# A change to a kernel

A Trainium2 kernel in raw Bass. Each change is traced through the code before it is run; then its result is given, and at the end why.

## The inputs

From the reference program:

~~~python
D_MODEL = 1024
BATCH = 1
SEQ = 256
DEPTH = 4
N_MIXERS = 3
BLOCK = 128
N_BUCKETS = 32
MAX_DISTANCE = 128
N_BIAS_CH = 16
DA_HEADS = 8
DA_QK_DIM = 64
DA_V_DIM = 2 * DA_QK_DIM
SB_HEADS = 16
SB_DIM = D_MODEL // SB_HEADS
SW_Q_HEADS = 16
SW_KV_HEADS = 4
SW_DIM = 64
SW_WINDOW = 128
D_FF = 2752
CONV_W = 3
EPS = 1e-6
NEG = -1e30
N_A = (DEPTH + 2) // 3
N_B = (DEPTH + 1) // 3
N_C = DEPTH // 3
DEPTH_2 = 1
PLE_DIM = 256
D_POOL = 512
POOL_WINDOWS = (2, 4, 8, 16)
N_POOL_GROUPS = len(POOL_WINDOWS)
POOL_GROUP = D_POOL // N_POOL_GROUPS
D_ATTN = D_MODEL - D_POOL
N_HEADS = 8
HEAD_DIM = D_ATTN // N_HEADS
MOBA_BLOCK = 256
MOBA_TOPK = 3
Q_CHUNK = 32
NUM_BUCKETS = 32
D_FF_2 = 2816
CONV_WIDTH = 3
D_IN = D_POOL + 3 * D_ATTN
_drawn_inputs = setup_inputs
def setup_inputs(seed=0):
    out = dict(first_inputs(seed))
    for name, value in second_inputs(seed + 1).items():
        if name != "x":
            out[name + "_2"] = value
    return out
def setup_inputs(seed=0):
    import zlib
    import numpy as np
    out = dict(_drawn_inputs(seed))
    spreads = {}
    factors = {'sw_sinks': 4.085, 'conv_b_2': 5.066}
    for name, (base, spread) in spreads.items():
        noise = np.random.default_rng([zlib.crc32(name.encode()), seed]).standard_normal(out[name].shape)
        drawn = base * np.exp(spread * noise) if base else spread * noise
        out[name] = __import__('jax').numpy.asarray(drawn.astype(out[name].dtype))
    for name, factor in factors.items():
        out[name] = (out[name] * factor).astype(out[name].dtype)
    return out
~~~

## The kernel

This version passes the check below. Parts that the changes do not touch are left out, as marked.

~~~python
from contextlib import ExitStack
import numpy as np
import concourse.bass as bass
import concourse.mybir as mybir
from concourse.alu_op_type import AluOpType as ALU
F32 = mybir.dt.float32
F32R = mybir.dt.float32r
ACT = mybir.ActivationFunctionType
P = 128
S = 256
QB = 128
D = 1024
DT = D // P
FT = 22
RING = 3
STD = DT * 2 * P
DOWN = FT * P
GATE = STD + 2 * 2 * P
NEG = -1e30
EPS = 1e-6
CAUSAL = QB + S
NVEC = 383
PARAM = {}
_n = 0
for _name, _width in (("attn_norm", 4 * DT), ("ffn_norm", 4 * DT), ("final_norm", DT),
                      ("mix_pre", DT), ("mix_post", DT), ("ffn_pre", DT), ("ffn_post", DT),
                      ("conv", 4 * FT * 8), ("conv2", FT * 4), ("subln", 2), ("sinks", 8 * 4),
                      ("pool_scale", 4), ("inv_count", 4 * 16)):
    PARAM[_name] = _n
    _n += _width
NPAR = _n
STAGES = []
SIZES = []
for _kind, _count, _width in (
        ("da", 12, STD), ("wo", 4, STD), ("up", FT, STD), ("down", DT, DOWN),
        ("sb", 12, STD), ("wo", 4, STD), ("up", FT, STD), ("down", DT, DOWN),
        ("sw", 6, STD), ("wo", 4, STD), ("up", FT, STD), ("down", DT, DOWN),
        ("da", 12, STD), ("wo", 4, STD), ("up", FT, STD), ("down", DT, DOWN),
        ("mix", 9, STD), ("wo", 4, STD), ("up", FT, STD), ("down", DT, DOWN),
        ("gate", 4, GATE)):
    STAGES.append((_kind, len(SIZES), _count))
    SIZES += [_width] * _count
CHUNKS = len(SIZES)
EXP_AND_LN = 6
WINDOWS = (2, 4, 8, 16)
POOL_STEPS = sum(w.bit_length() - 1 + 4 for w in WINDOWS)
HALF = P // 2
def lambda_init(layer):
    return 0.8 - 0.6 * float(np.exp(-0.3 * layer))
def build(nc, xT, w_std, w_down, w_gate, params, consts, lam, onehot, tables, pT, out):
    ctx = ExitStack()
    with ctx:
        def sb(name, shape, dt=F32):
            return ctx.enter_context(nc.sbuf_tensor(name, shape, dt))
        def sem(name):
            return ctx.enter_context(nc.semaphore(name))
        w_raw = sb("w_raw", [P, RING, DOWN])
        w_hi = sb("w_hi", [P, RING, DOWN], F32R)
        w_lo = sb("w_lo", [P, RING, DOWN], F32R)
        x = sb("x", [P, DT, S])
        h_hi = sb("h_hi", [P, DT, S], F32R)
# ... lines 62 to 67 stand in the diff
        neg_tri, neg_ones = cst[:, 2 * P:3 * P], cst[:, 3 * P:4 * P]
        proj = sb("proj", [P, 5, S])
        vtok = sb("vtok", [P, 2, S])
        tmp = sb("tmp", [P, 12, S])
        sq = sb("sq", [P, 2, 2 * S])
        acc = sb("acc", [P, 2 * S])
        rstd = sb("rstd", [P, S])
        small = sb("small", [P, 2, 5, 4])
        odd = sb("odd", [P, 8])
        wait_mark = sb("wait_mark", [P, 2])
        u_sb = sb("u_sb", [P, 4, S])
        prob = tmp[:, 0:6, :].rearrange("p a b -> p (a b)").rearrange("p (h m c) -> p h m c", h=2, m=2)
        probT = tmp[:, 6:12, :].rearrange("p a b -> p (a b)").rearrange("p (h m c) -> p h m c", h=2, m=2)
        hf = tmp[:, 4:12, :]
        cgate, cval = tmp[:, 0:3, :], tmp[:, 3:6, :]
        banks = [ctx.enter_context(nc.psum_tensor(f"bank{b}", [P, 2 * S], F32)) for b in range(8)]
        pj = banks[0:3]
        val_bank = banks[3:6]
        sc = banks[3:5]
        tp = banks[5:7]
        ov = banks[7]
        arrived = [sem(f"arrived{s}") for s in range(RING)]
        hi_ready = sem("hi_ready")
        lo_ready = sem("lo_ready")
        half_hi = sem("half_hi")
        half_lo = sem("half_lo")
        used = sem("used")
        bank_free = sem("bank_free")
        setup_in = sem("setup_in")
        x_in = [sem(f"x_in{a}") for a in range(2)]
        consts_in = sem("consts_in")
        lam_dots = sem("lam_dots")
        lam_exp = sem("lam_exp")
        tile6_done = sem("tile6_done")
        x_part = sem("x_part")
        x_main = sem("x_main")
        chain_a = sem("chain_a")
        sq_ready = sem("sq_ready")
        acc_done = sem("acc_done")
        x_ready = sem("x_ready")
        stat_done = sem("stat_done")
        rstd_done = sem("rstd_done")
        raw_hi = sem("raw_hi")
        raw_lo = [sem(f"raw_lo{e}") for e in range(2)]
        xg_done = sem("xg_done")
        raw_used = sem("raw_used")
        first_scaled = sem("first_scaled")
        hf_done = sem("hf_done")
        h_hi_done = sem("h_hi_done")
        h_lo_even = sem("h_lo_even")
        h_lo_odd = sem("h_lo_odd")
        conv_init = sem("conv_init")
        conv_part = sem("conv_part")
        gated = sem("gated")
# ... lines 122 to 127 stand in the diff
        dve_step = sem("dve_step")
        nmax_ready = sem("nmax_ready")
        sink_shift = sem("sink_shift")
        exp_done = sem("exp_done")
        probs_done = sem("probs_done")
        trans_done = sem("trans_done")
        probT_done = sem("probT_done")
        pv_done = sem("pv_done")
        head_out = sem("head_out")
        head_sq = sem("head_sq")
        head_stat = sem("head_stat")
        head_rstd = sem("head_rstd")
        head_norm = sem("head_norm")
        mix_hi = sem("mix_hi")
        mix_lo = sem("mix_lo")
        log_done = sem("log_done")
        sp_done = sem("sp_done")
        sp_masked = sem("sp_masked")
        cum_done = sem("cum_done")
        a_exp = sem("a_exp")
        a_masked = sem("a_masked")
        pool_hi = sem("pool_hi")
        pooled = sem("pooled")
        vec_psum = sem("vec_psum")
        vec_sb = sem("vec_sb")
        vec_out = sem("vec_out")
        tab_in = sem("tab_in")
        p_in = sem("p_in")
        p_hi = sem("p_hi")
        p_lo = sem("p_lo")
        sig_done = sem("sig_done")
        out_ready = sem("out_ready")
        stored = sem("stored")
        vec_dram = nc.dram_tensor("vec_dram", (3, 16, NVEC), F32, kind="Internal")
        def param(name, k=0, width=1):
            at = PARAM[name] + k
            return par[:, bass.ds(at, width)] if not isinstance(at, int) else par[:, at:at + width]
        def gain_of(app, k):
            if app >= 8:
                return param(("mix_pre", "ffn_pre")[app - 8], k)
            return param(("attn_norm", "ffn_norm")[app % 2], app // 2 * DT + k)
        def first_scaled_count(ffn, v):
            return 2 * ffn + v + 1
        def raw_count(app, k):
            return (app - 1) * DT + k + 1
        def raw_engine(app, k):
            if app >= 8:
                return int(k not in ((1, 4), (1, 3, 5))[app - 8])
            return int(k >= 6 or (app % 2 and k % 2))
        def raw_lo_count(app, k):
            e = raw_engine(app, k)
            return sum(raw_engine(a, t) == e for a in range(1, app + 1) for t in range(DT if a < app else k + 1))
        first_chunk = [c0 for kind, c0, _ in STAGES if kind in ("da", "sb", "sw", "mix", "up")]
        def slot_of(c0, k):
            return (c0 + k) % RING
        SUMS = {}
        added = parts = 0
        for name, singles in ([("x", False)]
                              + [(f"{k}{l}", k == "down") for l in range(4) for k in ("wo", "down")]
                              + [("final", False), ("wo4", False), ("res_a", False), ("down4", True)]):
            SUMS[name] = (added, parts, len(SUMS))
            added, parts = added + (7 if singles else 5), parts + (8 if singles else 5)
        def is_single(name):
            return name[0:4] == "down"
        def sum_part(name, j):
            if is_single(name):
                return (j, j + 1), (0, S), j % 2
            if j < 3:
                return (2 * j, 2 * j + 2), (0, 2 * S), j % 2
            return (j + 3, j + 4), ((j - 3) * S, (j - 2) * S), 1
        block = ctx.enter_context(nc.Block())
# ... lines 199 to 240 left out
        def _(act):
# ... lines 242 to 306 left out
            def mix_high(half, tile):
                act.wait_ge(pv_done, half + 1)
                act.copy(act_hi[:, tile, :], ov[:, 0:S]).then_inc(mix_hi, 1)
# ... lines 310 to 321 left out
            def head_high(d_half, slot, tile):
                act.wait_ge(head_norm, d_half + 1)
                act.copy(act_hi[:, tile, :], u_sb[:, slot, :]).then_inc(mix_hi, 1)
# ... lines 325 to 349 left out
            for kind, c0, n in STAGES:
                if kind in ("da", "sb", "sw", "mix"):
# ... lines 352 to 372 left out
                    if kind in ("da", "mix"):
# ... lines 374 to 376 left out
                        def group(i, more):
# ... lines 378 to 386 left out
                            if not more and not da:
                                act.wait_ge(used, at + 1)
                                for g in range(4):
                                    bank = pj[slot_of(g0, g // 2 * 2)]
                                    act.mul(act_hi[:, g, :], bank[:, g % 2 * S:g % 2 * S + S],
# ... lines 392 to 488 left out
                    else:
                        def evac_q(c, pair):
                            act.wait_ge(used, c + 1)
                            act.mul(proj[:, 2 * pair:2 * pair + 2, :].rearrange("p a b -> p (a b)"),
# ... lines 493 to 572 left out
                elif kind == "up":
                    convs = 2 if ffn < 4 else 1
                    def half_step(j, c, slot):
# ... lines 576 to 582 left out
                        act.copy(cval[0:HALF, slot, :], cgate[HALF:P, slot, :])
                        act.activation(cgate[0:HALF, slot, :], cgate[0:HALF, slot, :], ACT.Silu).then_inc(gated, 1)
# ... lines 585 to 616 left out
                elif kind == "down":
# ... lines 618 to 640 left out
                    elif layer == 4:
                        act.wait_ge(p_in, 16)
                        act.copy(act_hi[:, 0:2, :], u_sb[:, 0:2, :]).then_inc(p_hi, 1)
# ... lines 644 to 659 left out
        def _(dve):
# ... lines 661 to 667 left out
            def split_lo_halves(c0, layer):
                n = c0 + RING
                for a, wanted, count, signal in ((0, half_hi, layer + 1, half_lo),
                                                 (STD // 2, hi_ready, n + 1, lo_ready)):
                    part = slice(a, a + STD // 2)
# ... lines 673 to 721 left out
            def take_scores(half, s_half, turn, slot, sink):
# ... lines 723 to 725 left out
                for m in range(2):
                    table = (act_hi, act_lo)[m]
# ... lines 728 to 731 left out
                                                        bias, 1.0, NEG * 10,
                                                        ALU.add, ALU.max, small[:, slot, 0, n:n + 1])
                last.then_inc(scores_taken, 1)
                dve.wait_ge(scores_taken, s_half + 1)
                if sink is None:
                    dve.tensor_scalar(small[:, slot, 1, :], small[:, slot, 0, :], -1.0, None, ALU.mult)\
                       .then_inc(nmax_ready, 1)
                else:
                    col = param("sinks", 4 * sink, 4)
                    dve.tensor_tensor(small[:, slot, 0, :], small[:, slot, 0, :], col, ALU.max)\
                       .then_inc(dve_step, 1)
                    steps[0] += 1
                    wait_step()
                    dve.tensor_scalar(small[:, slot, 1, :], small[:, slot, 0, :], -1.0, None, ALU.mult)\
                       .then_inc(nmax_ready, 1)
                    dve.tensor_tensor(small[:, slot, 4, :], col, small[:, slot, 0, :], ALU.subtract)\
                       .then_inc(sink_shift, 1)
            def divide(s_half, slot, sink, base, lam_col=None):
                dve.wait_ge(exp_done, s_half + 1)
                done = 0
                def step(ins):
                    nonlocal done
                    done += 1
                    ins.then_inc(dve_step, 1)
                    dve.wait_ge(dve_step, base + done)
                if sink:
                    step(dve.tensor_tensor(small[:, slot, 2, :], small[:, slot, 2, :], small[:, slot, 4, :], ALU.add))
                step(dve.reciprocal(small[:, slot, 3, :], small[:, slot, 2, :]))
                spans = ((0, QB), (QB, CAUSAL))
                if lam_col is None:
                    for m in range(2):
                        for qb, (a, b) in enumerate(spans):
                            n = 2 * m + qb
                            last = dve.tensor_scalar(prob[:, slot, m, a:b], prob[:, slot, m, a:b],
                                                     small[:, slot, 3, n:n + 1], None, ALU.mult)
                else:
                    step(dve.tensor_scalar(small[:, slot, 4, 0:2], small[:, slot, 3, 2:4], lam_col, None, ALU.mult))
                    for qb, (a, b) in enumerate(spans):
                        ins = dve.tensor_scalar(prob[:, slot, 1, a:b], prob[:, slot, 1, a:b],
                                                small[:, slot, 4, qb:qb + 1], None, ALU.mult)
                    step(ins)
                    for qb, (a, b) in enumerate(spans):
                        last = dve.scalar_tensor_tensor(prob[:, slot, 0, a:b], prob[:, slot, 0, a:b],
                                                        small[:, slot, 3, qb:qb + 1], prob[:, slot, 1, a:b],
                                                        ALU.mult, ALU.add)
                last.then_inc(probs_done, 1)
                return done
            def add_normed(gain, signal, after=None):
                def scaled(k):
                    dve.scalar_tensor_tensor(tmp[:, k, :], tmp[:, k, :], param(gain, k),
                                             rstd[:, :], ALU.mult, ALU.mult).then_inc(dve_step, 1)
                    steps[0] += 1
                scaled(0)
                for k in range(DT):
                    if k + 1 < DT:
                        scaled(k + 1)
                    dve.wait_ge(dve_step, steps[0] - (1 if k + 1 < DT else 0))
                    dve.tensor_tensor(x[:, k, :], x[:, k, :], tmp[:, k, :], ALU.add).then_inc(signal, 1)
                    if after is not None:
                        after(k)
            def mix_low(half, tile):
                dve.wait_ge(mix_hi, half + 1)
                dve.tensor_tensor(act_lo[:, tile, :], ov[:, 0:S], act_hi[:, tile, :].bitcast(F32),
                                  ALU.subtract).then_inc(mix_lo, 1)
            def head_normed(d_half, slot, da_layer):
                dve.wait_ge(head_rstd, d_half * 2 + 2)
                dve.scalar_tensor_tensor(u_sb[:, slot, :], u_sb[:, slot, :], odd[:, 4 + da_layer:5 + da_layer],
                                         u_sb[:, 2 + slot, :], ALU.mult, ALU.mult).then_inc(head_norm, 1)
            def head_low(half, slot, tile):
                dve.wait_ge(mix_hi, half + 1)
                dve.tensor_tensor(act_lo[:, tile, :], u_sb[:, slot, :], act_hi[:, tile, :].bitcast(F32),
# ... lines 803 to 808 stand in the diff
            for j in range(3):
                add_squares("x", j)
            split_lo(0, 0, SIZES[0])
            def first_layer():
                for c in (1, 2):
                    split_lo(c, c, SIZES[c])
                dve.wait_ge(tab_in, 64)
                lam_sb = proj[:, 2:4, :]
                for l in range(2):
                    for a in range(2):
                        dve.tensor_tensor_reduce(tmp[:, 0, 64 * (2 * l + a):64 * (2 * l + a) + 64],
                                                 lam_sb[:, l, 128 * a:128 * a + 64],
                                                 lam_sb[:, l, 128 * a + 64:128 * a + 128], 1.0, 0.0,
                                                 ALU.mult, ALU.add, odd[:, 2 * l + a:2 * l + a + 1])\
                           .then_inc(lam_dots, 1)
                for t in range(3):
                    dve.wait_ge(vec_psum, t + 1)
                    dve.tensor_copy((sq[0:16, 0, 0:NVEC], sq[0:16, 1, 0:NVEC], acc[0:16, 0:NVEC])[t],
                                    banks[3 + t][0:16, 0:NVEC]).then_inc(vec_sb, 1)
                dve.wait_ge(lam_exp, 1)
                for l in range(2):
                    dve.tensor_tensor(odd[:, 2 * l:2 * l + 1], odd[:, 2 * l + 1:2 * l + 2], odd[:, 2 * l:2 * l + 1],
                                      ALU.subtract).then_inc(dve_step, 1)
                    dve.tensor_scalar(odd[:, 4 + l:5 + l], param("subln", l), 1.0 - lambda_init(3 * l), None,
                                      ALU.mult).then_inc(dve_step, 1)
                    steps[0] += 2
                wait_step()
                for l in range(2):
                    dve.tensor_scalar(odd[:, 2 * l:2 * l + 1], odd[:, 2 * l:2 * l + 1], -lambda_init(3 * l), None,
                                      ALU.add).then_inc(dve_step, 1)
                    steps[0] += 1
                wait_step()
            postponed = []
            def postponed_splits():
                for c0_, k_ in postponed:
                    next_split(c0_, k_)
                postponed.clear()
            def sum_behind(name, k):
                for t in (k - 1, k) if k == DT - 1 else (k - 1,):
                    if t >= 0 and raw_engine(app, t):
                        raw_low(app, t)
                if k % 2 and k > 1:
                    add_squares(name, k // 2 - 1)
            half = s_half = d_half = ffn = app = 0
            layer = 0
            da_layer = 0
            prev = "x"
            for kind, c0, n in STAGES:
                if kind in ("da", "sb", "sw", "mix"):
                    groups = 2 if kind == "mix" else 4
                    if c0 == 0:
                        dve.wait_ge(setup_in, 16)
                    normalise(app, SUMS[prev][2])
                    if c0:
                        scaled_first(c0, u_sb if kind == "mix" else proj,
                                     {"mix": (1.0, 1.0), "sw": (0.125, 0.125)}.get(kind, (0.125, 1.0)))
                    postponed_splits()
                    if c0 == 0:
                        first_layer()
                    app += 1
                    lead = 0
                    if kind == "mix":
                        for k in range(2):
                            next_split(c0, k)
                        lead = 2
                    g0 = c0 + lead
                    if kind in ("da", "mix"):
                        per = 3 if kind == "da" else 1
                        lam_col = odd[:, 2 * da_layer:2 * da_layer + 1] if kind == "da" else None
                        base = steps[0]
                        first_tile = 0 if kind == "da" else 4
                        da = kind == "da"
                        def group(i, more):
# ... lines 882 to 892 left out
                            if not more and not da:
                                dve.wait_ge(pool_hi, 4)
                                for g in range(4):
                                    bank = pj[slot_of(g0, g // 2 * 2)]
                                    last = dve.scalar_tensor_tensor(act_lo[:, g, :], bank[:, g % 2 * S:g % 2 * S + S],
                                                                    param("pool_scale", g),
                                                                    act_hi[:, g, :].bitcast(F32),
# ... lines 900 to 1018 left out
                elif kind == "up":
                    def half_step(j, c, slot):
# ... lines 1021 to 1029 left out
                        dve.tensor_tensor(cval[0:HALF, slot, :], cgate[0:HALF, slot, :], cval[0:HALF, slot, :],
# ... lines 1031 to 1080 left out
                elif kind == "down":
# ... lines 1082 to 1087 left out
                            dve.wait_ge(x_main, layer * DT + k + 1)
                            dve.tensor_tensor(x[:, k, :], pj[slot_of(c0, k)][:, S:2 * S], x[:, k, :], ALU.add)\
                               .then_inc(bank_free, 1)
                        if k < DT - 1:
                            add_squares(name, k)
                        if layer < 3 and raw_engine(app, k):
                            raw_low(app, k)
                        if k < DT - 1:
                            next_split(c0, k)
                    if layer == 3:
                        dve.wait_ge(rstd_done, SUMS[name][2] + 1)
                        for k in range(DT):
                            dve.scalar_tensor_tensor(x[:, k, :], x[:, k, :], param("final_norm", k),
                                                     rstd[:, :], ALU.mult, ALU.mult).then_inc(x_ready, 1)
                            sum_behind("final", k)
                        postponed.append((c0, DT - 1))
                        prev = "final"
                    elif layer == 4:
                        dve.wait_ge(p_hi, 1)
                        dve.tensor_tensor(act_lo[:, 0:2, :], u_sb[:, 0:2, :], act_hi[:, 0:2, :].bitcast(F32),
                                          ALU.subtract).then_inc(p_lo, 1)
                        dve.wait_ge(rstd_done, SUMS[name][2] + 1)
                        def low(k):
                            if k % 2:
                                dve.wait_ge(h_hi_done, app * DT + k)
                                dve.tensor_tensor(h_lo[:, k - 1, :], x[:, k - 1, :],
                                                  h_hi[:, k - 1, :].bitcast(F32),
                                                  ALU.subtract).then_inc(h_lo_even, 1)
                        add_normed("ffn_post", hf_done, low)
                        next_split(c0, DT - 1)
                    else:
                        prev = name
                        postponed.append((c0, DT - 1))
                    layer += 1
                else:
                    for k in range(n):
                        next_split(c0, k)
                        both = tmp[:, 2 * k:2 * k + 2, :].rearrange("p a b -> p (a b)")
                        xk = x[:, 2 * k:2 * k + 2, :].rearrange("p a b -> p (a b)")
                        dve.wait_ge(sig_done, k + 1)
                        dve.tensor_tensor(both, val_bank[k % 3][:, :], both, ALU.mult).then_inc(bank_free, 1)
                        dve.wait_ge(bank_free, RING + c0 + k + 1)
                        dve.tensor_tensor(xk, xk, both, ALU.add).then_inc(out_ready, 1)
        @block.gpsimd
        def _(pool):
            def bias_dma(table, s, slot, pair, free=True):
                if free:
                    pool.wait_ge(scores_taken, s - 1)
                for m, to in enumerate((act_hi, act_lo)):
                    src = bass.AP(tensor=vec_dram, offset=pair * (2 * NVEC) + (table * 16 + m) * NVEC,
                                  ap=[[1, P], [1, S]])
                    pool.dma_start(to[:, 8 + slot, :].bitcast(F32), src).then_inc(bias_in[slot], 16)
            def low_odd(app, source):
                for k in range(1, DT, 2):
                    pool.wait_ge(h_hi_done, app * DT + k + 1)
                    pool.tensor_tensor(h_lo[:, k, :], source[:, k, :], h_hi[:, k, :].bitcast(F32),
                                       ALU.subtract).then_inc(h_lo_odd, 1)
            products = [0]
            def raw_low(app):
                for k in range(DT):
                    if raw_engine(app, k):
                        continue
                    pool.wait_ge(raw_hi, raw_count(app, k))
                    products[0] += 1
                    pool.tensor_scalar(proj[:, k % 4, :], x[:, k, :], gain_of(app, k), None, ALU.mult)\
                        .then_inc(xg_done, 1)
                    pool.wait_ge(xg_done, products[0])
                    pool.tensor_tensor(h_lo[:, k, :], proj[:, k % 4, :], h_hi[:, k, :].bitcast(F32),
                                       ALU.subtract).then_inc(raw_lo[0], 1)
            own = [0]
            def step(ins):
                own[0] += 1
                ins.then_inc(pooled, 1)
                pool.wait_ge(pooled, own[0])
            for t in range(2):
                pool.dma_start(u_sb[0:33, 2 * t:2 * t + 2, :].rearrange("p a b -> p (a b)")[:, 0:NVEC], onehot[t])\
                    .then_inc(tab_in, 16)
            pool.dma_start(proj[0:33, 4, 0:48], tables).then_inc(tab_in, 16)
            pool.dma_start(proj[:, 2:4, :], lam).then_inc(tab_in, 16)
            s_half = ffn = app = layer = 0
            for kind, c0, n in STAGES:
                if kind in ("da", "sw", "mix"):
                    table = {"da": 0, "sw": 1, "mix": 2}[kind]
                    halves = 4 if kind == "mix" else 8
                    if c0:
                        pool.wait_ge(used, c0)
                    if c0 == 0:
                        low_odd(app, hf)
                        pool.wait_ge(vec_sb, 3)
                        for t, src in enumerate((sq[0:16, 0, 0:NVEC], sq[0:16, 1, 0:NVEC], acc[0:16, 0:NVEC])):
                            pool.dma_start(vec_dram[t], src).then_inc(vec_out, 16)
                        pool.wait_ge(vec_out, 48)
                    for b in range(2):
                        bias_dma(table, s_half + b, b, b, free=s_half > 0)
                    if c0:
                        low_odd(app, hf)
                    app += 1
                    if kind == "mix":
                        pool.wait_ge(bank_free, RING + c0 + 2)
                        for g, w in enumerate(WINDOWS):
                            src, k, at = u_sb[:, g, :], 1, 0
                            while k < w:
                                dst = sq[:, 0, at * S:at * S + S]
                                pool.tensor_copy(dst[:, 0:k], src[:, 0:k])
                                step(pool.tensor_tensor(dst[:, k:S], src[:, k:S], src[:, 0:S - k], ALU.add))
                                src, k, at = dst, 2 * k, 1 - at
                            dst = sq[:, 1, 0:S]
                            pool.tensor_tensor(dst[:, 0:16], src[:, 0:16], param("inv_count", 16 * g, 16), ALU.mult)
                            step(pool.tensor_scalar(dst[:, 16:S], src[:, 16:S], 1.0 / w, None, ALU.mult))
                            mean = sq[:, 1, S:2 * S]
                            step(pool.tensor_tensor(mean, dst, u_sb[:, g, :], ALU.subtract))
                            step(pool.tensor_copy(act_hi[:, 16 + g, :], mean))
                            step(pool.tensor_tensor(act_lo[:, 16 + g, :], mean,
                                                    act_hi[:, 16 + g, :].bitcast(F32), ALU.subtract))
                    if kind == "da":
                        with pool.Fori(1, halves // 2) as i:
                            for b in range(2):
                                bias_dma(table, i * 2 + (s_half + b), b, i * 2 + b)
                    else:
                        for h in range(2, halves):
                            bias_dma(table, s_half + h, h % 2, h)
                    s_half += halves
                elif kind == "sb":
                    low_odd(app, hf)
                    app += 1
                    def mask(buffer, slot, m):
                        v = buffer[:, slot, m, :].rearrange("p (b c) -> p b c", c=P)[:, 0:3:2, :]
                        return pool.affine_select(out=v, in_=v, compare_op=ALU.is_gt, fill=0.0, base=0,
                                                  pattern=[[0, 2], [1, P]], channel_multiplier=-1)
                    for i in range(4):
                        for slot in range(2):
                            for m in range(2):
                                pool.wait_ge(sp_done, i * 4 + (2 * slot + m + 1))
                                mask(prob, slot, m).then_inc(sp_masked, 1)
                        for slot in range(2):
                            for m in range(2):
                                pool.wait_ge(a_exp, i * 4 + (2 * slot + m + 1))
                                mask(probT, slot, m).then_inc(a_masked, 1)
                elif kind == "wo":
                    raw_low(app)
                    low_odd(app, hf)
                    app += 1
                elif kind == "up":
                    def split_act(j, c, slot):
                        n_ = j + ffn * FT
                        if ffn < 4:
                            pool.wait_ge(prod_done, n_ + 1)
                        else:
                            pool.wait_ge(bank_free, c + (RING + 1))
                        rows = slice(0, HALF if ffn < 4 and isinstance(j, int) and j == FT - 1 else P)
                        pool.tensor_copy(act_hi[:, bass.ds(j, 1), :].squeeze(1) if not isinstance(j, int) else
                                         act_hi[rows, j, :], cval[rows, slot, :]).then_inc(act_hi_done, 1)
                        pool.wait_ge(act_hi_done, n_ + 1)
                        pool.tensor_tensor(act_lo[rows, j, :], cval[rows, slot, :], act_hi[rows, j, :].bitcast(F32),
# ... lines 1242 to 1256 left out
        def _(pe):
            def product(dst, weights, moving, start=True, stop=True, shared=False):
                for k, ((wh, wl), (xh, xl)) in enumerate(zip(weights, moving)):
                    first, last = start and k == 0, stop and k == len(weights) - 1
# ... lines 1261 to 1264 left out
            def wide_product(bank, weights, moving, start, stop):
                for k, ((wh, wl), (xh, pair)) in enumerate(zip(weights, moving)):
                    pe.matmul(bank[:, 0:S], wl, xh, start=start and k == 0, stop=False, skip_group_check=True)
                    done = pe.matmul(bank[:, :], wh, pair, start=False, stop=stop and k == len(weights) - 1,
# ... lines 1269 to 1306 left out
            def pair(c, slot, dsts, app, shared=True, raw=None):
# ... lines 1308 to 1310 left out
            def project(c, slot, app=None, raw=None):
                if app is not None:
                    pair(c, slot, (pj[slot][:, 0:S], pj[slot][:, S:2 * S]), app, raw=raw)
# ... lines 1314 to 1323 left out
            def out_part(c, slot, tile, a, b, dst=None, start=None):
# ... lines 1325 to 1328 left out
                done = product(pj[slot][:, tile * S:tile * S + S] if dst is None else dst,
                               [w_tile(slot, f, 2 * P, tile * P) for f in range(a, b)],
                               [(act_hi[:, f, :], act_lo[:, f, :]) for f in range(a, b)],
# ... lines 1332 to 1392 left out
            for kind, c0, n in STAGES:
                if kind in ("da", "mix"):
# ... lines 1395 to 1417 left out
                    def beside(i, more, k, part):
# ... lines 1419 to 1430 left out
                        elif k == 0:
# ... lines 1432 to 1437 left out
                            for g in (2 * part, 2 * part + 1):
                                done = product(bank[:, g % 2 * S:g % 2 * S + S], [w_tile(slot, g, P, 0)],
                                               [(act_hi[:, 16 + g, :], act_lo[:, 16 + g, :])])
# ... lines 1441 to 1577 left out
                        else:
                            k, a, b = outs[j]
                            if part == 0:
                                pe.wait_ge(mix_lo, half + b)
                            out_part(c0 + n + k, slot_of(c0, k), part, a, b)
                    for j in range(8):
                        q, s = half + j, s_half + j
                        transposes(s, j % 2, 2)
                        if j < 6:
                            pe.wait_ge(bank_free, RING + c0 + (4, 4, 5, 5, 6, 6)[j])
                            scores(s + 2, (j + 2) % 4, key_tile(j + 2))
                        beside(j, 0)
                        pe.wait_ge(probT_done, s + 1)
                        heads(q, j % 2, [P * (j // 4), P * (j // 4) + 64])
                        beside(j, 1)
                    half += 8
                    s_half += 8
                    app += 1
                elif kind == "wo":
                    def finish(k, upto):
                        a = filled.get(k, 0)
                        if a == 0:
                            chunk_ready(c0 + k)
                        for t in range(2 if a < upto else 0):
                            out_part(c0 + k, slot_of(c0, k), t, a, upto)
                        filled[k] = upto
                    if len(filled) == 3:
                        pe.wait_ge(mix_lo, half - 1)
                        finish(0, DT - 1)
                    pe.wait_ge(mix_lo, half)
                    if layer == 4:
                        pe.wait_ge(bank_free, RING + c0)
                    for k in range(3):
                        finish(k, DT)
                    slot = slot_of(c0, 3)
                    pe.wait_ge(half_lo, layer + 1)
                    pe.wait_ge(bank_free, c0 + 3 + 1)
                    for t, dst in enumerate((pj[slot][:, 0:S], val_bank[slot][:, 0:S])):
                        out_part(c0 + 3, slot, t, 0, DT // 2, dst, start=True)
                        if t == 0:
                            pe.wait_ge(lo_ready, c0 + 3 + 1)
                        done = out_part(c0 + 3, slot, t, DT // 2, DT, dst)
                        if t == 0:
                            done.then_inc(tile6_done, 1)
                    prev = f"wo{layer}"
                    if layer == 4:
                        statistic(prev)
                        prev = "res_a"
                elif kind == "up":
                    def up(c, slot):
                        chunk_ready(c)
                        outputs(slot, 0, pj[slot][:, 0:S])
                        outputs(slot, 1, val_bank[slot][:, 0:S]).then_inc(used, 1)
                    slot0 = slot_of(c0, 0)
                    pair(c0, slot0, (pj[slot0][:, 0:S], val_bank[slot0][:, 0:S]), app, shared=False, raw=prev)
                    slot1 = slot_of(c0, 1)
                    pair(c0 + 1, slot1, (pj[slot1][:, 0:S], val_bank[slot1][:, 0:S]), app, shared=False)
                    with pe.Fori(0, (n - 2) // RING) as i:
                        for k in range(RING):
                            up(i * RING + (c0 + 2 + k), slot_of(c0, 2 + k))
                    for k in range((n - 2) // RING * RING + 2, n - 1):
                        up(c0 + k, slot_of(c0, k))
                    if layer < 4:
                        chunk_ready(c0 + n - 1)
                        slot = slot_of(c0, n - 1)
                        outputs(slot, 0, pj[slot][:, 0:S]).then_inc(used, 1)
                    else:
                        up(c0 + n - 1, slot_of(c0, n - 1))
                    app += 1
                elif kind == "down":
                    def down(c, slot, a=0, b=FT):
# ... lines 1649 to 1666 stand in the diff
                    pe.wait_ge(act_free, RING + ffn * FT + FT)
                    for k in range(2):
                        down(c0 + k, slot_of(c0, k), early, FT)
                    with pe.Fori(0, 2) as i:
                        for k in range(RING):
                            down(i * RING + (c0 + 2 + k), slot_of(c0, 2 + k))
                    prev = f"down{layer}"
                    if layer >= 3:
                        statistic(prev)
                        prev = "final"
                    ffn += 1
                    layer += 1
                else:
                    def embedding(k):
                        slot = slot_of(c0, k)
                        chunk_ready(c0 + k)
                        for t in range(2):
                            product(val_bank[k % 3][:, t * S:t * S + S],
                                    [w_tile(slot, DT + f, 2 * P, t * P) for f in range(2)],
                                    [(act_hi[:, f, :], act_lo[:, f, :]) for f in range(2)])
                    pe.wait_ge(p_lo, 1)
                    embedding(0)
                    embedding(1)
                    slot0 = slot_of(c0, 0)
                    for k in range(n):
                        slot = slot_of(c0, k)
                        if k > 1:
                            embedding(k)
                        if k == 0:
                            first_outputs(app, [(pj[slot][:, t * S:t * S + S],
                                                 lambda k_, t=t: (w_tile(slot0, k_, 2 * P, t * P), h_tile(k_), False))
                                                for t in range(2)]).then_inc(used, 1)
                            continue
                        outputs(slot, 0, pj[slot][:, 0:S])
                        outputs(slot, 1, pj[slot][:, S:2 * S]).then_inc(used, 1)
def _rows(w):
    return w.reshape(-1, P, w.shape[-1]).transpose(1, 0, 2)
def _chunk(*columns):
    return _rows(np.concatenate(columns, axis=1)).reshape(P, -1)
def _vector(v):
    return v.reshape(-1, P).T
def _heads(w, heads):
    return np.concatenate([w[:, 64 * h:64 * h + 64] for h in heads], axis=1)
def _buckets():
    dist = np.arange(NVEC) - 127
    d = np.maximum(dist, 0)
    large = 16 + (np.log(np.maximum(d, 1).astype(np.float32) / np.float32(16))
                  / np.float32(np.log(128 / 16)) * np.float32(16)).astype(np.int32)
    bucket = np.where(d < 16, d, np.minimum(large, 31))
    return dist, np.where(dist < 0, 32, bucket)
def kernel(**inputs):
    import concourse.bacc as bacc
    from concourse.bass_utils import run_bass_kernel_spmd as run
    a = {k: np.asarray(v) for k, v in inputs.items()}
    FF = a["ffn_w_down"].shape[1]
    std, down = [], []
    def grouped(w, first, groups, k_at, v_at):
        for i in range(groups):
            for t in (2 * i, 2 * i + 1):
                std.append(_chunk(w[:, first + P * t:first + P * t + P], w[:, k_at + P * t:k_at + P * t + P]))
            std.append(_chunk(w[:, v_at + 2 * P * i:v_at + 2 * P * i + 2 * P]))
    def pairs(w):
        for k in range(4):
            std.append(_chunk(w[:, 2 * P * k:2 * P * k + 2 * P]))
    def ffn(up, dn, width):
        pad = FT * P - width
        gate, val = (np.pad(up[:, g * width:(g + 1) * width], ((0, 0), (0, pad))) for g in range(2))
        for j in range(FT):
            if pad and j == FT - 1:
                half = P - pad
                std.append(_chunk(gate[:, P * j:P * j + half], val[:, P * j:P * j + half],
                                  np.zeros((D, 2 * pad), np.float32)))
# ... lines 1739 to 1744 left out
    for layer in range(4):
# ... lines 1746 to 1750 left out
        else:
# ... lines 1752 to 1755 left out
            w_o = np.concatenate([w_o[64 * h:64 * h + 64] for pair in sw_tiles for h in pair])
# ... lines 1757 to 1770 left out
    for layer in range(4):
# ... lines 1772 to 1789 left out
    rows = np.arange(P)
    consts = np.concatenate([np.eye(P), np.ones((P, P)), -(rows[:, None] >= rows[None, :]).astype(np.float32),
# ... lines 1792 to 1815 left out
~~~

## The check

Each version is built for the chip and then run in the instruction-level simulator with its race detector on. The run must end, and the outputs must be finite and agree with the reference within bounds. A version can fail by a data race, a semaphore race, a deadlock, NaN or inf, wrong values, a read of memory that it has not written, or a refusal by the build. The simulator fills memory that was never written with NaN and refuses most reads of bytes that still belong to an earlier tile.

## Change 1, to the kernel above

~~~diff
--- before.py
+++ after.py
@@ -62,6 +62,7 @@
         h_lo = sb("h_lo", [P, DT, S], F32R)
         act_both = sb("act_both", [P, FT, 2, S], F32R)
         act_hi, act_lo = act_both[:, :, 0, :], act_both[:, :, 1, :]
+        act_pad = act_both[HALF:P, FT - 1, :, :].rearrange("p a b -> p (a b)")
         par = sb("par", [P, NPAR])
         cst = sb("cst", [P, 4 * P])
         ident, ones = cst[:, 0:P], cst[:, P:2 * P]
@@ -122,6 +123,7 @@
         prod_done = sem("prod_done")
         act_hi_done = sem("act_hi_done")
         act_free = sem("act_free")
+        pad_zero = sem("pad_zero")
         bias_in = [sem(f"bias_in{b}") for b in range(2)]
         scores_done = sem("scores_done")
         scores_taken = sem("scores_taken")
@@ -803,6 +805,7 @@
                                   ALU.subtract).then_inc(mix_lo, 1)
             for b, free in enumerate([bank_free] * RING + [act_free] * RING):
                 dve.memset(small[:, b // 5, b % 5, :], 0.0).then_inc(free, 1)
+            dve.memset(act_pad.bitcast(F32), 0.0).then_inc(pad_zero, 1)
             dve.memset(odd[:, 7:8], EPS).then_inc(dve_step, 1)
             steps[0] += 1
             wait_step()
@@ -1649,18 +1652,18 @@
                         if a == 0:
                             chunk_ready(c)
                         weights = [w_tile(slot, k, P, 0) for k in range(a, b)]
-                        rows = [slice(0, HALF if layer < 4 and k == FT - 1 else P) for k in range(a, b)]
-                        weights = [tuple(w[r, :] for w in pair) for r, pair in zip(rows, weights)]
                         if layer < 4:
-                            hidden = [(act_hi[r, k, :], act_both[r, k, :, :].rearrange("p a b -> p (a b)"))
-                                      for r, k in zip(rows, range(a, b))]
+                            hidden = [(act_hi[:, k, :], act_both[:, k, :, :].rearrange("p a b -> p (a b)"))
+                                      for k in range(a, b)]
                             done = wide_product(pj[slot], weights, hidden, a == 0, b == FT)
                         else:
-                            hidden = [(act_hi[r, k, :], act_lo[r, k, :]) for r, k in zip(rows, range(a, b))]
+                            hidden = [(act_hi[:, k, :], act_lo[:, k, :]) for k in range(a, b)]
                             done = product(pj[slot][:, 0:S], weights, hidden, start=a == 0, stop=b == FT)
                         if b == FT:
                             done.then_inc(used, 1)
                     early = FT - 3
+                    if layer == 0:
+                        pe.wait_ge(pad_zero, 1)
                     pe.wait_ge(act_free, RING + ffn * FT + early)
                     for k in range(2):
                         down(c0 + k, slot_of(c0, k), 0, early)
~~~

### Trace

**Step 1. The diff, hunk by hunk.**
- Hunk 1 adds `act_pad`, an access pattern over `act_both[HALF:P, FT - 1, :, :]`: partitions 64 to 127, tile 21, high and low halves, flattened to 512 columns. It allocates nothing.
- Hunk 2 adds the semaphore `pad_zero`.
- Hunk 3 adds one VectorE `memset` of `act_pad.bitcast(F32)` to 0.0, with one increment of `pad_zero`.
- Hunk 4, in `down`, deletes `rows` and the row-sliced weights, so tile 21 contracts over 128 partitions in layers 0 to 3 as well. It also adds `pe.wait_ge(pad_zero, 1)` once, at layer 0, before the first early part.

**Step 2. Shape of the new view.** `act_both` is `[P, FT, 2, S]` = [128, 22, 2, 256]. Indexing 64:128 and 21 leaves [64, 2, 256]. The last two dimensions have steps 256 and 1, so `(a b)` merges into 512 contiguous elements. The largest offset in the row is 21·512 + 511 = 11263, and the row has 22·512 = 11264 elements, so it stays in bounds. Partitions are still dim 0, one row per step, as the Trainium skill on SBUF requires.

**Step 3. Is the memset legal?** It starts at partition 64, covers 64 partitions, and writes 4-byte elements at an offset that is a multiple of 4. It has no tensor input, so no pair of inputs can start in different quadrants. `bitcast(F32)` on a slice of this same storage already appears as `to[:, 8 + slot, :].bitcast(F32)` for a DMA destination. The bit pattern of 0.0 has an empty mantissa, so its float32r reading is also exactly 0. Whether the builder wants a float32r matmul operand to come from an instruction whose output is typed F32R is something the Trainium skill does not say. No printed line shows such a refusal; this remains a small residue.

**Step 4. Is the increment met, and only by one source?** The printed uses of `pad_zero` are one increment, outside any loop, and one wait for 1. The memset waits on nothing itself. The `free` memsets before it write `small`, and the next one writes `odd[:, 7:8]`; neither overlaps tile 21. VectorE runs its queue in order and nothing after the memset is needed for it to finish. The value therefore goes 0 to 1 early and the PE wait passes. No cycle can form through it.

**Step 5. Does the wait precede every PE read of the new rows?** In layer 0, PE reaches `early = FT - 3` = 19, then `if layer == 0: pe.wait_ge(pad_zero, 1)`, then `down(c0 + k, ..., 0, early)` for tiles 0 to 18. Tile 21 is first read in `down(c0 + k, slot_of(c0, k), early, FT)` with k in {19, 20, 21}, after the additional `act_free` wait. The Fori(0, 2) trips with three chunks each (c0+2 to c0+7) also come after it. Layers 1 to 4 come later on the same PE queue. The increment is attached to the memset itself, so it marks completion of the write. Ordering holds for both the `xh` read (256 columns, high) and the `pair` read (512 columns, high and low).

**Step 6. Who else writes rows 64 to 127 of tile 21?** Printed writers of the act storage are:
- mixer outputs at `tile`;
- bias DMAs at 8 and 9;
- pooled features at 16 to 19;
- layer 4 `act_hi[:, 0:2, :]`;
- `split_act` at j.

For j = 21 and ffn < 4, `split_act` uses `rows = slice(0, HALF)`, provided j is a Python int. The GpSimd call sites are left out. In the passing code, a non-int last j would have processed the unused half too, so the literal condition indicates a peeled call. Its writes cover partitions 0 to 63, disjoint from the pad. Some attention lines are left out, so another user of tile 21 cannot be excluded by sight, but none is printed. If one wrote finite values there, step 8 decides whether they matter.

**Step 7. Does the fifth block race?** In ffn 4 `rows` is P, so GpSimd writes rows 64 to 127 of tile 21. Layer 3 PE reads now cover those rows, which is a new write-after-read pair. The read is the same matmul that already read rows 0 to 63, and the write is the same instruction that already wrote rows 0 to 63. An order that protects the lower rows is an order between those two instructions, hence the upper rows too. The printed wait `pool.wait_ge(bank_free, c + (RING + 1))` depends on layer 4 `up` results. PE issues those after layer 3 `down`, and the skill states matmuls complete in program order. The memset against that write is ordered through `pad_zero` to PE, then on to GpSimd.

**Step 8. Are the new weight rows defined?** `w_tile(slot, 21, P, 0)` now supplies 128 partitions of `w_hi` and `w_lo`. Layer 4 already read all of them. For layers 0 to 3, D_FF is 2752 = 21·128 + 64, and FT·P = 2816, so pad = 64. `_rows` reshapes to `(-1, P, ...)`, which 2752 rows would not satisfy, and `ffn` computes `pad` for this purpose. The `np.pad` of `up` is printed; the one for `dn` is left out. Uninitialised SBUF would need a chunk DMA or a split restricted to 64 rows. The printed split slices (`part`) cut columns only, and the chunk width DOWN is uniform. Finite weights times a zero hidden value add 0; a zero weight row would also cancel a finite leftover from step 6.

**Step 9. Accumulation flags.** Removing the slice changes K from 64 to 128 only. Output stays at M = 128, with columns 0:256 then 0:512, so the same bank and quadrants are written. The start flag still sits on k == 0 with `a == 0`. After it, the wide matmul adds to columns 0:256, whose bits are set, and overwrites 256:512, whose bits were cleared. Nothing about this changed. In layer 4 `rows` was already P for all k, so its products are identical.

**Step 10. Removed protections and resources.** The deleted lines carried no waits. One more semaphore joins a list of about one hundred, against the 256 on the core, of which some are reserved. No SBUF growth occurs. Column groups and moving size stay at or below 512.

**Step 11. Weighing.** No failure follows from the printed lines. The riskiest new access is PE's read of partitions 64 to 127 of tile 21 in layer 0, which would be NaN if unwritten. It is closed by `dve.memset(act_pad.bitcast(F32), 0.0).then_inc(pad_zero, 1)` together with `pe.wait_ge(pad_zero, 1)`. Residual risk is a builder rule on float32r producers and the unprinted tile users. The forecast is that this version will pass.

Verdict before the run: it passes the check (chance of passing: 86 in 100).

### Result

The version passed the check. It also gave the right result on a Trainium2 chip.

## Why change 1 passed

A near version failed with a data race:

~~~text
RaceCondition: Serialization hazard (Pool instruction with Q7 core 0 writing SBUF partitions 64-79 then Pool instruction with Q7 core 4 writing SBUF partitions 64-79): the earlier instruction is Pool instruction #5 and engine Pool is only synchronized with Pool instructions through #4 when the current instruction issues; two Q7 cores both reading, or both writing, the same 16 SBUF partitions at the same time can corrupt data and hang the Pool engine (seen on trn2 hardware). Make the Pool engine wait for the earlier instruction's completion before it issues the current one.
Earlier instruction:
[cut]
~~~

From that version to this one:

~~~diff
--- before.py
+++ after.py
@@ -806,4 +806,5 @@
             for b, free in enumerate([bank_free] * RING + [act_free] * RING):
                 dve.memset(small[:, b // 5, b % 5, :], 0.0).then_inc(free, 1)
+            dve.memset(act_pad.bitcast(F32), 0.0).then_inc(pad_zero, 1)
             dve.memset(odd[:, 7:8], EPS).then_inc(dve_step, 1)
             steps[0] += 1
@@ -1162,5 +1163,4 @@
                 ins.then_inc(pooled, 1)
                 pool.wait_ge(pooled, own[0])
-            pool.memset(act_pad.bitcast(F32), 0.0).then_inc(pad_zero, 1)
             for t in range(2):
                 pool.dma_start(u_sb[0:33, 2 * t:2 * t + 2, :].rearrange("p a b -> p (a b)")[:, 0:NVEC], onehot[t])\
~~~

The easiest place to break is PE's new read of partitions 64 to 127 of tile 21. Through layer 3 the last `split_act` writes only `slice(0, HALF)`, so without a fill PE would read memory that was never written. `dve.memset(act_pad.bitcast(F32), 0.0).then_inc(pad_zero, 1)` fills those rows in both halves of `act_both`. `pe.wait_ge(pad_zero, 1)` at layer 0 stands before every such read, and the increment sits on the memset itself.

The engine of that memset matters too. The near version issued it as `pool.memset`, its operand starting at partition 64, so core 0 writes 64-79. A later Pool instruction starting at partition 0 gives 64-79 to core 4. The message does not name the pair; the second is likely `low_odd`'s first `pool.tensor_tensor(h_lo[:, k, :], ...)`, since the lines between are DMAs and a wait on `h_hi_done`, none on the memset. The bytes differ; the cores' partitions collide.

The Trainium skill adds that consecutive Pool instructions are no barrier between Q7 cores. `pad_zero` held back PE only, never Pool. On VectorE no Q7 core does the fill, and the printed Pool compute operands start at partition 0.

The trace in hindsight. The forecast was right. Steps 5 and 8 decided it: the wait stands before all reads of the new rows, and hidden zeros meet weights judged finite. One step is false. Step 10 says "about one hundred"; the printed declarations total 78 with `pad_zero`, counting `arrived` as three and `x_in`, `raw_lo` and `bias_in` as two each, still under the 256 on the core, of which some are reserved. Steps 6 and 8 rested partly on left-out lines: the last `split_act` call, other users of tile 21 and the padding of `dn`. The result settles step 3's doubt about a float32r operand filled through a `bitcast(F32)` memset, and the build's acceptance. Step 7 ordered the fill before GpSimd's layer 4 write.

To carry over. When a fill is added for a partition range starting above 0, check that its completion reaches every reader. If it runs on Pool, also check that Pool waits for it before an output with another start partition gives the same 16 partitions to a different Q7 core.
